# A change to a kernel

A Trainium2 kernel in Tile. Each change is traced through the code before it is run; then its result is given, and at the end why.

## The inputs

From the reference program:

~~~python
D_MODEL = 1024
BATCH = 1
SEQ = 2048
DEPTH = 1
DEC_BATCH = 1
DEC_SEQ = 64
PAST_LEN = 256
CHUNK = 64
Q_BLOCK = 128
MLA_HEADS = 8
MLA_NOPE = 64
MLA_ROPE = 32
MLA_QK = MLA_NOPE + MLA_ROPE
MLA_V = 64
MLA_Q_RANK = 384
MLA_KV_RANK = 256
ROPE_THETA = 10000.0
GLA_HEADS = 4
GLA_DK = 64
GLA_DV = 128
GLA_GATE_RANK = 16
GLA_TAU = 16.0
MIX_WIDTH = MLA_HEADS * MLA_V + GLA_HEADS * GLA_DV
FFN_DIM = 2816
CONV_W = 3
EPS = 1e-6
COL_SIZES = (MLA_Q_RANK, MLA_KV_RANK, MLA_ROPE, GLA_HEADS * GLA_DK, GLA_HEADS * GLA_DK,
             GLA_HEADS * GLA_DV, GLA_GATE_RANK, GLA_HEADS * GLA_DV)
IN_COLS = (MLA_Q_RANK + MLA_KV_RANK + MLA_ROPE + 2 * GLA_HEADS * GLA_DK
           + GLA_HEADS * GLA_DV + GLA_GATE_RANK + GLA_HEADS * GLA_DV)
kernel_name = 'hybrid_mla_gla_convffn_stream_step'
_drawn_inputs = setup_inputs
def setup_inputs(seed: int = 0) -> dict:
    key = jax.random.key(seed)
    ks = list(jax.random.split(key, 32))
    def nrm(i, shape, s=1.0):
        return jax.random.normal(ks[i], shape, jnp.float32) * s
    def gain(i, n):
        return 1.0 + nrm(i, (DEPTH, n), 0.02)
    return {
        'x_prompt': nrm(0, (BATCH, SEQ, D_MODEL)),
        'x_sample': nrm(1, (DEC_BATCH, DEC_SEQ, D_MODEL)),
        'c_prompt': nrm(2, (BATCH, D_MODEL)),
        'c_sample': nrm(3, (DEC_BATCH, D_MODEL)),
        'cache_ckv': nrm(4, (DEPTH, DEC_BATCH, PAST_LEN, MLA_KV_RANK)),
        'cache_kpe': nrm(5, (DEPTH, DEC_BATCH, PAST_LEN, MLA_ROPE)),
        'state_gla': nrm(6, (DEPTH, DEC_BATCH, GLA_HEADS, GLA_DK, GLA_DV)),
        'state_ffn_conv': nrm(7, (DEPTH, DEC_BATCH, CONV_W - 1, FFN_DIM)),
        'w_ada': nrm(8, (DEPTH, D_MODEL, 6 * D_MODEL), 0.5 * D_MODEL ** -0.5),
        'b_ada': nrm(9, (DEPTH, 6 * D_MODEL), 0.02),
        'g_norm1': gain(10, D_MODEL),
        'w_in': nrm(11, (DEPTH, D_MODEL, IN_COLS), D_MODEL ** -0.5),
        'g_qa': gain(12, MLA_Q_RANK),
        'w_uq': nrm(13, (DEPTH, MLA_Q_RANK, MLA_HEADS * MLA_QK), MLA_Q_RANK ** -0.5),
        'g_qn': gain(14, MLA_QK),
        'g_kva': gain(15, MLA_KV_RANK),
        'w_ukv': nrm(16, (DEPTH, MLA_KV_RANK, MLA_HEADS * (MLA_NOPE + MLA_V)), MLA_KV_RANK ** -0.5),
        'g_kn': gain(17, MLA_QK),
        'w_a2': nrm(18, (DEPTH, GLA_GATE_RANK, GLA_HEADS * GLA_DK), GLA_GATE_RANK ** -0.5),
        'b_a2': nrm(19, (DEPTH, GLA_HEADS * GLA_DK), 0.1),
        'g_gla': gain(20, GLA_DV),
        'w_out': nrm(21, (DEPTH, MIX_WIDTH, D_MODEL), MIX_WIDTH ** -0.5),
        'g_norm2': gain(22, D_MODEL),
        'w_up': nrm(23, (DEPTH, D_MODEL, 2 * FFN_DIM), D_MODEL ** -0.5),
        'w_conv': nrm(24, (DEPTH, CONV_W, FFN_DIM), CONV_W ** -0.5),
        'b_conv': nrm(25, (DEPTH, FFN_DIM), 0.02),
        'w_down': nrm(26, (DEPTH, FFN_DIM, D_MODEL), FFN_DIM ** -0.5),
    }
def setup_inputs(seed=0):
    import zlib
    import numpy as np
    out = dict(_drawn_inputs(seed))
    spreads = {}
    factors = {'cache_ckv': 3.493,
     'cache_kpe': 6.719,
     'g_qa': 8.0,
     'w_uq': 3.264,
     'g_qn': 8.0,
     'g_kva': 3.025,
     'g_kn': 8.0,
     'g_gla': 8.0,
     'g_norm2': 2.818,
     'b_conv': 8.0}
    for name, (base, spread) in spreads.items():
        noise = np.random.default_rng([zlib.crc32(name.encode()), seed]).standard_normal(out[name].shape)
        drawn = base * np.exp(spread * noise) if base else spread * noise
        out[name] = __import__('jax').numpy.asarray(drawn.astype(out[name].dtype))
    for name, factor in factors.items():
        out[name] = (out[name] * factor).astype(out[name].dtype)
    return out
~~~

## The kernel

This version passes the check below. Parts that the changes do not touch are left out, as marked.

~~~python
from contextlib import ExitStack
import numpy as np
import concourse.bacc as _bacc
import concourse.bass as bass
import concourse.tile as tile
from concourse import mybir
from concourse._compat import with_exitstack
from concourse.bass_utils import run_bass_kernel_spmd as _run
F32 = mybir.dt.float32
F32R = mybir.dt.float32r
BF16 = mybir.dt.bfloat16
U8 = mybir.dt.uint8
# ... lines 13 to 16 left out
DRAM = bass.MemoryType.DRAM
P = 128
D = 1024
KD = D // P
SEQ = 2048
SMP = 64
PAST = 256
NT = SEQ // P
TOK = SEQ + SMP
KEYS = SEQ + PAST + SMP
NKT = 19
HM = 8
NOPE = 64
ROPE = 32
QK = NOPE + ROPE
# ... lines 32 to 35 left out
GDV = 128
GR = 16
FF = 2816
NF = FF // P
EPS = 1e-6
SCALE = QK ** -0.5
C_KV = QR
C_GQ = QR + KVR + ROPE
C_GV = C_GQ + 512
C_LR = C_GV + 512
IN_COLS = C_LR + GR + 512
# ... lines 47 to 53 stand in the diff
def kernel_body(
    ctx: ExitStack,
    tc: tile.TileContext,
    x_prompt, x_sample, c_prompt, c_sample, cache_ckv, cache_kpe, state_gla, state_ffn_conv,
    w_ada, b_ada, g_norm1, w_in, g_qa, w_uq, g_qn, g_kva, w_ukv, g_kn, w_a2, b_a2, g_gla,
    w_out, g_norm2, w_up, w_conv, b_conv, w_down,
    c_ident, c_fold, c_rope, c_sums, c_masks, c_hide,
    y_prompt, y_sample, ckv_prompt, kpe_prompt, gla_prompt, conv_prompt,
    ckv_sample, kpe_sample, gla_sample, conv_sample,
):
    nc = tc.nc
    V, S, G, T, Q = nc.vector, nc.scalar, nc.gpsimd, nc.tensor, nc.sync
    cst = ctx.enter_context(tc.tile_pool(name="cst", bufs=1))
    dr = ctx.enter_context(tc.tile_pool(name="dr", bufs=1, space=DRAM))
    ps = ctx.enter_context(tc.tile_pool(name="ps", bufs=8, space=PSUM))
    sm = ctx.enter_context(tc.tile_pool(name="sm", bufs=4))
# ... lines 70 to 73 left out
    def split(hi, lo, src, hi_eng="act", lo_eng=None):
        if hi_eng == "act":
            S.copy(hi, src)
        else:
            V.tensor_copy(hi, src)
        (lo_eng or V).tensor_tensor(lo, src, hi.bitcast(F32), op=ALU.subtract)
    def mm3(out, lhs, rhs, first, last):
        pairs = ((lhs[0], rhs[0]), (lhs[0], rhs[1]), (lhs[1], rhs[0]))
        for i, (a, b) in enumerate(pairs):
            T.matmul(out, a, b, start=first and i == 0, stop=last and i == 2)
    def rsqrt(dst, src, scale, bias, n, w):
        m = sm.tile([P, w], F32, tag=f"ms{w}", name="ms")
        V.tensor_scalar(m[:n], src, scale, bias, op0=ALU.mult, op1=ALU.add)
        G.tensor_tensor(dst, m[:n], mhalf[:n, :w], op=ALU.pow)
    ident = const([P, P], "ident")
    Q.dma_start(ident, c_ident)
    mhalf = const([P, 8], "mhalf")
    G.memset(mhalf, -0.5)
    hT_d = [dr.tile([P, KD, P if t < NT else SMP], F32, tag=f"hTd{t}", name=f"hT_d{t}") for t in range(NT + 1)]
    qT_d = dr.tile([HM, QK, TOK], F32, tag="qTd", name="qT_d")
    kT_d = dr.tile([HM, QK, KEYS], F32, tag="kTd", name="kT_d")
# ... lines 95 to 101 stand in the diff
    c_0 = ExitStack()
    rows = [c_0.enter_context(tc.tile_pool(name="r0", bufs=1)).tile([16, P], F32, tag="rows0", name="rows0")]
    as_rows = lambda a: a.rearrange("o (k p) -> (o k) p", p=P)
    cols = const([P, 37], "cols")
    def rows_to_cols(i):
        n, c0 = ((16, 0), (21, 16))[i]
        pt = bank()
        T.transpose(pt[:, :n], rows[i], ident[:n, :n])
        V.tensor_copy(cols[:, c0:c0 + n], pt[:, :n])
    Q.dma_start(rows[0][0:8], as_rows(c_prompt))
    Q.dma_start(rows[0][8:16], as_rows(c_sample))
    rows_to_cols(0)
    c_0.close()
    cs = const([P, KD, 2], "cs")
# ... lines 116 to 127 left out
    def gains(pool):
        rows.append(pool.tile([21, P], F32, tag="rows1", name="rows1", bufs=1))
        V.memset(rows[1], 0.0)
        Q.dma_start(rows[1][0:8], as_rows(g_norm1))
        Q.dma_start(rows[1][8:16], as_rows(g_norm2))
        Q.dma_start(rows[1][16:19], as_rows(g_qa))
        Q.dma_start(rows[1][19:20, :NOPE], g_qn[:, :NOPE])
        Q.dma_start(rows[1][20:21, :NOPE], g_kn[:, :NOPE])
# ... lines 136 to 139 left out
        V.scalar_tensor_tensor(gqk_col[:NOPE], cols[:NOPE, 35:36], SCALE, cols[:NOPE, 36:37],
                               op0=ALU.mult, op1=ALU.mult)
        yield
    mod_a = [const([P, KD, 2], f"mod_a{i}") for i in range(2)]
    mod_b = [const([P, KD, 2], f"mod_b{i}") for i in range(2)]
# ... lines 145 to 152 left out
    def ada_rows(pool, ci, po, bb):
        mod, half = divmod(ci, 2)
        row = pool.tile([2, 512], F32, tag="ada_r", name="ada_r", bufs=2)
        V.tensor_tensor(row, po[:2, :], bb, op=ALU.add)
# ... lines 157 to 165 left out
        ks = slice(half * 4, half * 4 + 4)
        if is_scale:
            gcol = cols[:, 16 + 8 * i + half * 4:16 + 8 * i + half * 4 + 4]
            for s in range(2):
                V.scalar_tensor_tensor(mod_a[i][:, ks, s], src[:, :, s], 1.0, gcol, op0=ALU.add, op1=ALU.mult)
        else:
            V.tensor_copy(mod_b[i][:, ks, :], src)
    def ada_first(pool, mod):
        bbs = [ada_bias(pool, 2 * mod + i) for i in range(2)]
        ws = []
        for k in range(KD):
            w = stage(pool)
            Q.dma_start(w, w_ada[k * P:(k + 1) * P, mod * D:(mod + 1) * D])
            ws.append(w)
        yield
        po = [bank(), bank()]
        for k in range(KD):
            for i in range(2):
                T.matmul(po[i][:2, :], cs[:, k, :], ws[k][:, i * 512:(i + 1) * 512], start=k == 0, stop=k == KD - 1)
# ... lines 185 to 189 left out
        run(*gens_)
    def stage(pool):
        return pool.tile([P, D], F32, tag="wst", name="wst", bufs=10)
    def ada_later(pool, cis):
        for ci in cis:
            bb = ada_bias(pool, ci)
            acc_ = [pool.tile([P, 512], F32, tag=f"ada_acc{s}", name=f"ada_acc{s}") for s in range(2)]
            for k in range(KD):
                w = ada_w(pool, ci, k, 4)
                for s in range(2):
                    if k == 0:
                        V.tensor_scalar(acc_[s], w, cs[:, k, s:s + 1], None, op0=ALU.mult)
                    else:
                        V.scalar_tensor_tensor(acc_[s], w, cs[:, k, s:s + 1], acc_[s], op0=ALU.mult, op1=ALU.add)
# ... lines 204 to 207 left out
            for s in range(2):
                parts = [pool.tile([P, 512], F32R, tag="wst", name=f"ada_p{i}", bufs=4) for i in range(2)]
                split(*parts, acc_[s], lo_eng=G)
# ... lines 211 to 214 left out
    def run(*gens):
        for g in gens:
            for _ in g:
                pass
    def norm_rows(pool, x, n, bufs=1):
        junk = pool.tile([P, D], BF16, tag="junk", name="junk", bufs=1)
# ... lines 221 to 223 left out
        rsqrt(r[:n], ss[:n], 1.0 / D, EPS, n, 1)
        xn = pool.tile([P, D], F32, tag="xn", name="xn", bufs=bufs)
        V.tensor_scalar(xn[:n], x[:n], r[:n], None, op0=ALU.mult)
        return xn
    def modulate_T(xn, n, i, seq, hT):
        for half in range(2):
# ... lines 230 to 233 left out
            for j in range(4):
                k = half * 4 + j
                a, b = mod_a[i][:, k, seq:seq + 1], mod_b[i][:, k, seq:seq + 1]
                if j % 2:
                    S.activation(hT[:, k, :n], pt[:, j * n:(j + 1) * n], AF.Identity, scale=a, bias=b)
                else:
                    V.tensor_scalar(hT[:, k, :n], pt[:, j * n:(j + 1) * n], a, b, op0=ALU.mult, op1=ALU.add)
    c_g = ctx.enter_context(ExitStack())
    G_COLS = ((1024, 272), (0, 512), (512, 512), (1296, 256))
    w_g = {}
    def alloc_wg(pool, c, ks):
        w = G_COLS[c][1]
        for i in range(2):
            t_ = pool.tile([P, len(ks), w], F32R, tag=f"w_g{c}_{ks[0]}_{i}", name=f"w_g{c}_{ks[0]}_{i}")
            for j, k in enumerate(ks):
                w_g[c, k, i] = t_[:, j]
    def load_wg(pool, c, k, bufs):
        c0, w = G_COLS[c]
        s = pool.tile([P, 512], F32, tag="wst", name="wst", bufs=bufs)
        Q.dma_start(s[:, :w], w_in[k * P:(k + 1) * P, C_GQ + c0:C_GQ + c0 + w])
        split(w_g[c, k, 0], w_g[c, k, 1], s[:, :w])
    b_ = {}
    wh = None
    def gla_tile(t, n, seq, src, pos0, tok0):
        hT = wh.tile([P, KD, P], F32, tag="hT", name="hT")
        Q.dma_start(hT[:, :, :n], hT_d[t])
        hs = [wh.tile([P, KD, P], F32R, tag=f"hs{i}", name=f"hs{i}", bufs=2) for i in range(2)]
        split(hs[0][:, :, :n], hs[1][:, :, :n], hT[:, :, :n])
        yield "load"
        pr = {}
        def proj(c, k0, k1):
            c0, w = G_COLS[c]
            if k0 == 0:
                pr[c] = bank()
            for k in range(k0, k1):
                mm3(pr[c][:n, :w], [hs[i][:, k, :n] for i in range(2)],
                    [w_g[c, k, i] for i in range(2)], k == 0, k == KD - 1)
        proj(0, 0, KD)
# ... lines 272 to 274 left out
        S.copy(lr[:n], plr[:n, :GR])
        og = b_.get("wk", wh).tile([P, 512], F32, tag="og", name="og")
# ... lines 277 to 279 left out
        for k in range(0, KD, 4):
# ... lines 281 to 284 left out
        wk = b_["wk"]
# ... lines 286 to 288 left out
        S.copy(lT[:GR, :n], pt[:GR, :n])
        proj(1, 4, KD)
# ... lines 291 to 294 left out
        S.copy(qk[:n, 256:], pr[1][:n, 256:])
# ... lines 296 to 300 left out
        V.scalar_tensor_tensor(lg[:n], pz[:n, :256], 0.0, az[:n], op0=ALU.min, op1=ALU.subtract)
        lgs = [wk.tile([P, 256], F32R, tag=f"lgs{i}", name=f"lgs{i}") for i in range(2)]
        split(lgs[0][:n], lgs[1][:n], lg[:n])
        dp = wk.tile([P, 256], F32, tag="lg", name="dp")
        G.tensor_tensor(dp[:n], qk[:n, :256], qk[:n, 256:], op=ALU.mult)
# ... lines 306 to 309 left out
        def values(k):
            proj(2, k, k + 2)
            if k == KD - 2:
                S.copy(v[:n], pr[2][:n])
        ahead = KD if t < NT else AHEAD
# ... lines 315 to 323 left out
        V.tensor_reduce(diag[:n], dp[:n].rearrange("n (h e) -> n h e", e=GDK), axis=AX.X, op=ALU.add)
        state = b_["st"][seq]
        a_sb = b_["att"][2 if seq else t % 2]
# ... lines 327 to 336 left out
        def blocks(l, a, two):
            return a.rearrange("p h (b two w) -> p h two b w", two=2, w=LEVELS[l])[:, :, two]
        levels = [l for l in range(7) if 2 * LEVELS[l] <= n]
        for l in levels:
            V.tensor_tensor(blocks(l, ke[:, :, l, :n], 0), blocks(l, e[:, :, l + 1, :n], 0),
                            blocks(l, qkT[:, 2:4, :n], 0), op=ALU.mult)
            for r in range(2):
                rs = slice(r * 64, r * 64 + 64)
                V.tensor_tensor(qe[rs, l, :, r, :n // 2].rearrange("p h (b w) -> p h b w", w=LEVELS[l]),
                                blocks(l, e[rs, :, l + 1, :n], 1), blocks(l, qkT[rs, 0:2, :n], 1), op=ALU.mult)
        V.tensor_tensor(q0[:, :, :n], e[:, :, 0, :n], qkT[:, 0:2, :n], op=ALU.mult)
        V.tensor_tensor(kl7[:, :, :n], e[:, :, 8, :n], qkT[:, 2:4, :n], op=ALU.mult)
# ... lines 349 to 357 left out
        gate = sg.rearrange("p (h e) -> p h e", e=GDV)
# ... lines 359 to 431 left out
    with ExitStack() as c1:
        w1 = c1.enter_context(tc.tile_pool(name="w1", bufs=1))
        st = c1.enter_context(tc.tile_pool(name="st1", bufs=2))
        wk = c1.enter_context(tc.tile_pool(name="wk1", bufs=1))
        c_u = c1.enter_context(ExitStack())
        wu = c_u.enter_context(tc.tile_pool(name="wu", bufs=1))
# ... lines 438 to 468 left out
        def keys(ckv, kpe, n, tab, kt):
# ... lines 470 to 503 left out
            ks = wk.tile([P, HM, QK], F32, tag="ks", name="ks")
# ... lines 505 to 594 left out
        with tc.tile_pool(name="st0", bufs=2, side="right") as st0:
# ... lines 596 to 681 left out
    def after_projections():
        nonlocal wr
        wr = c_r.enter_context(tc.tile_pool(name="wr", bufs=2, side="right"))
        for i in range(2):
            kk0.append(wr.tile([QK + 4, KEYS], F32R, tag=f"kk0_{i}", name=f"kk0_{i}", bufs=1))
            qq0.append(wr.tile([QK + 4, 512], F32R, tag=f"qq0_{i}", name=f"qq0_{i}", bufs=1))
        hide = []
        for i in range(2):
            hide.append(wr.tile([QK + 4, 512], F32, tag="qkst", name="hide", bufs=2))
# ... lines 691 to 697 left out
        head0.append(0)
        head0.append(load_q(0, 1536, 512))
# ... lines 700 to 702 left out
    def load_head(h):
# ... lines 704 to 709 left out
        for c0 in range(0, KEYS, 512):
            w = min(512, KEYS - c0)
            s = wr.tile([QK, 512], F32, tag="qkst", name="qkst", bufs=2)
            Q.dma_start(s[:, :w], kT_d[h, :, c0:c0 + w])
            split(kk[0][:QK, c0:c0 + w], kk[1][:, c0:c0 + w], s[:, :w], "dve", V if h == 0 else G)
            yield
        for p, j0, j1 in ((P, 0, 6), (P, 6, 12), (P, 12, NKT - 1), (64, NKT - 1, NKT)):
            V.tensor_copy(vv[:p, j0:j1, :64], sv[:p, j0:j1])
            G.tensor_tensor(vv[:p, j0:j1, 64:], sv[:p, j0:j1], vv[:p, j0:j1, :64].bitcast(F32), op=ALU.subtract)
            yield
    def load_q(h, tok0, w):
# ... lines 721 to 724 left out
        split(qq[0][:QK, :w], qq[1][:, :w], s[:, :w], "dve", G)
# ... lines 726 to 729 left out
    def unit(h, kk, vv, tok0, nq, qn, key0, widths, masked):
# ... lines 731 to 736 left out
        def scores(i, c):
            w = widths[i]
            nt = -(-w // P)
            cuts = [min(w, P * ((nt * j) // nch)) for j in range(nch)] + [w]
# ... lines 741 to 747 left out
            ks = [kk[j][:QK, key0 + a:key0 + b] for j in range(2)]
            rows = QK + 4 if masked and c == nch - 1 else QK
            T.matmul(po[:qn, :b - a], qq[0][:rows, i * qn:(i + 1) * qn], kk[0][:rows, key0 + a:key0 + b],
                     start=True, stop=False)
            T.matmul(po[:qn, :b - a], qs[0], ks[1], start=False, stop=False)
            T.matmul(po[:qn, :b - a], qs[1], ks[0], start=False, stop=True)
# ... lines 754 to 759 left out
            def expo(j):
# ... lines 761 to 763 left out
                box["p", i].append((a, b, pr))
                S.activation(pr[:qn, :b - a], box["s", i, j][:qn, :b - a], AF.Exp, bias=nb,
                             accum_out=ls[:qn, i, j:j + 1])
            exps.extend(lambda j=j: expo(j) for j in range(nch))
        def turn(j):
            kn = min(P, wmax - j * P)
            i0 = next(i for i in range(nq) if widths[i] > j * P)
            cs_ = slice(i0 * qn, nq * qn)
# ... lines 772 to 776 left out
            split(pp[0][:kn, cs_], pp[1][:kn, cs_], pt[:kn, cs_])
            box["t", j] = (kn, cs_, pp)
            for i in range(nq):
                for a, b, _ in box["p", i]:
# ... lines 781 to 793 left out
        def close():
            oT = wk.tile([P, 512], F32, tag="oT", name="oT", bufs=1)
            S.copy(oT[:, :nq * qn], box["o"][:, :nq * qn])
            l = sm.tile([P, 4], F32, tag="l", name="l")
            V.tensor_reduce(l[:qn, :nq], ls[:qn, :nq, :nch], axis=AX.X, op=ALU.add)
            rl = sm.tile([P, 4], F32, tag="rl", name="rl")
            V.reciprocal(rl[:qn, :nq], l[:qn, :nq])
            box["c"] = oT, rl
        def finish():
# ... lines 803 to 807 left out
            V.tensor_tensor(ob[:qn, :nq], pf[:qn, :nq * 64].rearrange("p (i e) -> p i e", e=64),
                            rl[:qn, :nq].unsqueeze(2).to_broadcast([qn, nq, 64]), op=ALU.mult)
            Q.dma_start(mix_d[tok0 // 512][:, h * 64:(h + 1) * 64].rearrange("(i p) e -> p i e", p=qn),
                        ob[:qn, :nq])
        return ([lambda i=i, c=c: scores(i, c) for i in range(nq) for c in range(nch)],
                [lambda j=j: step(j) for j in range(nk + SKEW)], close, finish)
    units = []
    for h in range(HM):
        for g in (3, 0, 4, 2, 1):
            if g < 4:
                units.append((h, g * 512, 4, P, 0, [(4 * g + i + 1) * P for i in range(4)], True))
            else:
                units.append((h, SEQ, 1, SMP, SEQ, [PAST + SMP], False))
    def stream_scores():
        more_ = iter(())
        n_sc = 0
        nxt_ = unit(0, *heads[0], *units[0][1:])
        for u, spec in enumerate(units):
            sc, *va = nxt_
            h = spec[0]
            if u % 5 == 0 and h + 1 < HM:
                run(more_)
                more_ = load_head(h + 1)
                next(more_)
            if u % 5 == 2:
                s = wk.tile([P, D], F32, tag="wst", name="wst", bufs=1)
                Q.dma_start(s, w_out[h * P:(h + 1) * P])
                split(*w_o[h], s, lo_eng=G)
# ... lines 836 to 838 left out
            for j, f in enumerate(sc):
# ... lines 840 to 845 left out
                if j == len(sc) - 1:
                    exps[-1] = lambda f=exps[-1], v=(spec, va): (f(), ready.append(v))
# ... lines 848 to 851 left out
    def stream_values():
        late = []
        while True:
            while not ready:
                if late:
                    late[0][0] -= 1
                    if late[0][0] <= 0:
                        late.pop(0)[1]()
                yield None
            spec, (va, close, finish) = ready.pop(0)
            open_[0] = True
            cost = spec[2] * spec[3] * max(spec[5]) / len(va) / 512 / P * 0.86
            for f in va:
                f()
                for e in late:
                    e[0] -= 1
                if late and late[0][0] <= 0:
                    late.pop(0)[1]()
                yield cost
            open_[0] = False
            close()
            late.append([2, finish])
# ... lines 874 to 876 left out
    with ExitStack() as c2:
        wx = c2.enter_context(tc.tile_pool(name="wx", bufs=1))
# ... lines 879 to 886 left out
        wk = c2.enter_context(tc.tile_pool(name="wk2", bufs=1))
        for i in range(3):
            V.memset(att[i], 0.0)
        G.memset(ke, 0.0)
        G.memset(qe, 0.0)
# ... lines 892 to 896 left out
        b_.update(wk=wk, att=att, e=e, ke=ke, kl7=kl7, qe=qe, q0=q0, st=(st_p, st_s))
        gens = gla
        ada = ada_later(wk, range(4, 12))
        for t in range(len(tiles) + 1):
            g = gens[t] if t < len(tiles) else iter(())
            prev = gens[t - 1] if t else iter(())
            nxt = gens[t + 1] if t + 1 < len(tiles) else iter(())
# ... lines 904 to 908 left out
            if t == len(tiles):
                fill = lambda: step(tail.pop(0)) if tail else None
            step(prev)
            fill()
            step(nxt)
            step(ada)
            for _ in range(2):
                if t:
                    step(g)
                step(prev)
                fill()
            step(g)
            step(prev)
            fill()
            for _ in range(4):
                if t != NT or _ < AHEAD // 2:
                    step(g)
                step(prev)
                fill()
                step(ada) if _ % 2 else None
            step(g)
            step(prev)
            step(g)
            if t == NT:
                for _ in range(AHEAD, KD, 2):
                    step(g)
                c_g.close()
                first_head = after_projections()
                tail = [first_head if c == "h" else s_steps for c in TAIL]
        run(first_head, ada)
        for hh in range(2):
            Q.dma_start(gla_prompt.rearrange("(r q) d e -> q d r e", q=2)[hh], st_p[hh * 64:hh * 64 + 64])
            Q.dma_start(gla_sample.rearrange("(r q) d e -> q d r e", q=2)[hh], st_s[hh * 64:hh * 64 + 64])
# ... lines 942 to 954 stand in the diff
        mT = [wk.tile([P, KD, P], F32R, tag=f"mT{i}", name=f"mT{i}", bufs=2) for i in range(2)]
        for half in range(2):
            pt = bank()
            for j in range(4):
                k = half * 4 + j
                T.transpose(pt[:, j * n:(j + 1) * n], mx[:n, k * P:(k + 1) * P], ident[:n, :n])
            hs_ = slice(half * 4, half * 4 + 4)
            split(mT[0][:, hs_, :n], mT[1][:, hs_, :n], pt[:, :4 * n].rearrange("p (j t) -> p j t", t=n))
        yield "mT"
        po = [bank(), bank()]
        for k in range(KD):
            for c in range(2):
# ... lines 967 to 978 stand in the diff
        comb = wk.tile([P, 8, 4, 64], F32, tag="comb", name="comb", bufs=1)
        for kh in range(2):
            pt = bank()
            for j in range(4):
                k = kh * 4 + j
                T.transpose(pt[:, j * n:(j + 1) * n], xn[:n, k * P:(k + 1) * P], ident[:n, :n])
            for j in range(4):
                k = kh * 4 + j
                a, b = mod_a[1][:, k, seq:seq + 1], mod_b[1][:, k, seq:seq + 1]
                dst = comb[:, kh:kh + 3:2, j, :hn]
                v = pt[:, j * n:(j + 1) * n].rearrange("p (y c) -> p y c", y=2)
                if j % 2:
                    S.activation(dst, v, AF.Identity, scale=a, bias=b)
                else:
                    V.tensor_scalar(dst, v, a, b, op0=ALU.mult, op1=ALU.add)
        c_ = lambda s: comb[:, s, :, :hn]
        G.tensor_tensor(c_(4), c_(2), c_(0), op=ALU.subtract)
# ... lines 996 to 1010 stand in the diff
        c3.enter_context(tc.manual_schedule(engines={mybir.EngineType.PE,mybir.EngineType.Activation}))
        more = True
        while more:
            blocked = exps and alive[0] >= NPR
            if not blocked and (ta * 0.86 / 0.64 <= tb + LEAD or not ready and not open_[0]):
                d = next(s_steps, None)
                more = d is not None
                ta += d or 0.0
            else:
                tb += next(v_steps) or 0.0
        next(outs[0])
        for _ in range(2):
            while next(v_steps) is not None:
                pass
            for _ in range(8):
# ... lines 1026 to 1049 stand in the diff
        return [fw.tile(list(shape), F32R, tag=f"{tag}{i}", name=f"{tag}{i}", bufs=bufs) for i in range(2)]
    def block_sum(raw, n):
        a11, a12, a21, a22 = raw["a"][:, :4], raw["a"][:, 4:], raw["g"][:, :4], raw["g"][:, 4:]
        raw[n] = s = fw.tile([P, 4, P], F32, tag="sraw", name="sraw", bufs=4)
        x, y, op = {5: (a21, a22, ALU.add), 6: (raw.get(5), a11, ALU.subtract),
                    7: (a11, a21, ALU.subtract), 3: (a12, raw.get(6), ALU.subtract)}[n]
        G.tensor_tensor(s, x, y, op=op)
# ... lines 1057 to 1110 stand in the diff
        def parts(a, y, off, nt, smp):
            np_, hp_ = nt * P, nt * 64
            out = [(slice(0, hp_), a[:, off:off + np_].rearrange("p (t y c) -> p t y c", y=2, c=64)[:, :, y])]
            if smp:
                o = off + np_ + 2 + 32 * y
                out.append((slice(hp_, hp_ + 32), a[:, o:o + 32].unsqueeze(1)))
            return out
        def cols3(a, s):
# ... lines 1119 to 1124 stand in the diff
            mm = 12 * (cols_ / 2.4 + 13) / 1000
            o = {}
            w_next = {}
            seq = [1, 6, 2, 5, "d", 3, "d", 7, "d", 4] + ["d"] * 8
            end, t = {}, base
            def product(m, s, bank_of, first):
                if first:
                    o[bank_of] = bank()
                b = o[bank_of]
                for k in range(4):
                    for i, j in ((0, 0), (0, 1), (1, 0)):
                        T.matmul(b[:, :cols_], w[m][i][:, k], h2[m][j][:, k, :cols_],
# ... lines 1137 to 1139 left out
            for x in seq:
                if x == "d":
                    if behind:
                        t = behind.pop(0)(t)
                    elif n == 0:
                        t += 1.0
                else:
                    at(t, product, x, 0, *where[x])
                    t = end[x] = t + mm
            after = t
            behind.clear()
            def keep(name, b):
                o[name] = wk.tile([P, HW], F32, tag=name, name=name)
                S.copy(o[name][:, :cols_], o[b][:, :cols_])
            def add_bank(b):
                V.tensor_tensor(o["m1"][:, :cols_], o["m1"][:, :cols_], o[b][:, :cols_], op=ALU.add)
            def sum_kept(a, b):
                G.tensor_tensor(o[a][:, :cols_], o[a][:, :cols_], o[b][:, :cols_], op=ALU.add)
            def border():
# ... lines 1159 to 1163 left out
                if smp:
                    V.tensor_copy(a[:, nt * P + 2:nt * P + 4], hist[:, :, f])
            def first_half():
                for s, v in parts(o["a"], 0, 2, nt, smp):
                    S.copy(v, cols3(o["b1"], s))
            def second_half():
                for s, v in parts(o["a"], 1, 2, nt, smp):
                    V.tensor_tensor(v, cols3(o["m1"], s), cols3(o["b5"], s), op=ALU.add)
            def border_out():
                e = nt * P
                V.tensor_copy(halo[:, f, :] if t0 + nt < NT else cout[0][:, :, f], o["a"][:, e:e + 2])
                if smp:
                    V.tensor_copy(cout[1][:, :, f], o["a"][:, tot:tot + 2])
            col = lambda j: fcol[:, j, f:f + 1]
# ... lines 1178 to 1180 left out
            def tap(j):
                v = o["cv"][:, :tot]
                V.scalar_tensor_tensor(v, o["a"][:, j:j + tot], col(j), v, op0=ALU.mult, op1=ALU.add)
            def gelu():
                S.activation(o["cv"][:, :tot], o["cv"][:, :tot], AF.Gelu_apprx_tanh)
            def gated(y, name, eng):
                for s, v in parts(o["cv"], y, 0, nt, smp):
                    eng.tensor_tensor(v, v, cols3(o[name], s), op=ALU.mult)
            def u_hi():
                o["u"] = [wk.tile([P, 768], F32R, tag=f"u{i}", name=f"u{i}") for i in range(2)]
                S.copy(o["u"][0][:, :tot], o["cv"][:, :tot])
            def lo(out, src, eng):
                eng.tensor_tensor(out[1], src, out[0].bitcast(F32), op=ALU.subtract)
            def u_lo():
                u = o["u"]
                V.tensor_tensor(u[1][:, :tot], o["cv"][:, :tot], u[0][:, :tot].bitcast(F32), op=ALU.subtract)
            at(base + .5, border)
            at(end[1] + .1, keep, "m1", "b1")
            at(end[6] + .1, add_bank, "b6")
            at(end[2] + .1, first_half)
            at(end[5] + .1, keep, "m5", "b5")
            at(end[3] + .1, second_half)
            at(end[3] + .9, tap0)
            at(end[3] + .95, border_out)
            at(end[3] + 2.7, tap, 1)
            at(end[3] + 3.7, tap, 2)
            at(end[3] + 4.8, gelu)
            at(end[7] + .1, keep, "m7", "b7")
            at(end[7] + .6, sum_kept, "m7", "m1")
            at(end[7] + 1.7, sum_kept, "m5", "m7")
            at(max(end[7] + 2.8, end[3] + 5.7), gated, 1, "m5", G)
            at(end[4] + .1, add_bank, "b7")
            at(end[4] + .65, gated, 0, "m1", V)
            at(after + .1, u_hi)
            at(after + 1.3, u_lo)
# ... lines 1216 to 1227 stand in the diff
                    at(end[6] + 2.1 + 1.3 * i, block_sum, raw, m)
                def hi(m):
                    w_next[m] = two(f"wu{m}_")
                    S.copy(w_next[m][0], block(raw, m))
                delay = {1: .6, 6: .2, 2: .6, 5: .6, 3: 1.8, 7: 2.1, 4: .2}
                for m, _ in PRODUCTS:
                    g = m in (3, 5, 6, 7)
                    late = {7: max(end[7] + 3.7, end[3] + 6.6), 4: after + 3.7}.get(m, end[m] + delay[m] + .6)
# ... lines 1236 to 1274 stand in the diff
                            T.matmul(po[c][:rows_], o["u"][a][:, c0:c0 + rows_],
                                     o["wd"][b][:, c * 512:(c + 1) * 512], start=a + b == 0, stop=a == 1)
                def add():
                    o["acc", i] = acc[i]
# ... lines 1279 to 1319 stand in the diff
                T.transpose(pt[:2 * NF, :P], cout[s].rearrange("p j f -> p (j f)"), ident)
                ob = wk.tile([P, 768], F32, tag="cv", name="ob")
                V.tensor_copy(ob[:2 * NF, :P], pt[:2 * NF, :P])
                Q.dma_start(dst.rearrange("j (f p) -> (j f) p", p=P), ob[:2 * NF, :P])
        base += 4.0
        for i, d in enumerate(behind):
            if i == 2:
                at(base + .01, conv_state)
            base = d(base)
        c8.enter_context(tc.manual_schedule(engines={
            mybir.EngineType.PE, mybir.EngineType.Activation, mybir.EngineType.DVE, mybir.EngineType.Pool}))
        for _, _, fn, args in sorted(events, key=lambda e: e[:2]):
            fn(*args)
    c7.close()
    c5.close()
# ... lines 1335 to 1358 left out
OUTS = {
    "y_prompt": (SEQ, D), "y_sample": (SMP, D), "ckv_prompt": (SEQ, KVR), "kpe_prompt": (SEQ, ROPE),
    "gla_prompt": (GH, GDK, GDV), "conv_prompt": (2, FF), "ckv_sample": (SMP, KVR), "kpe_sample": (SMP, ROPE),
    "gla_sample": (GH, GDK, GDV), "conv_sample": (2, FF),
# ... lines 1363 to 1373 left out
def _arrays(inputs):
    out = {}
    for n, a in inputs.items():
# ... lines 1377 to 1379 left out
        elif n in ("cache_ckv", "cache_kpe", "state_gla", "state_ffn_conv"):
# ... lines 1381 to 1385 left out
def kernel(**inputs):
    arrays = _arrays(inputs)
    nc = _build(arrays)
    res = _run(nc, [arrays], core_ids=[0]).results[0]
    lead = {"y_prompt": 1, "y_sample": 1}
    return tuple(np.asarray(res[n]).reshape((1,) * lead.get(n, 2) + OUTS[n]) for n in OUTS)
~~~

## The check

Each version is built for the chip and then run in the instruction-level simulator with its race detector on. The run must end, and the outputs must be finite and agree with the reference within bounds. A version can fail by a data race, a semaphore race, a deadlock, NaN or inf, wrong values, a read of memory that it has not written, or a refusal by the build. The simulator fills memory that was never written with NaN and refuses most reads of bytes that still belong to an earlier tile. Tile gives a tile its slot at its first write; tiles of one tag take their slots in the order in which the code first writes them, while other ready work may be reordered; a deadlock over slots is found when the kernel is built.

## Change 1, to the kernel above

~~~diff
--- before.py
+++ after.py
@@ -47,7 +47,7 @@
 LEVELS = (64, 32, 16, 8, 4, 2, 1)
 AHEAD = 2
 TAIL = 'hhhsshss'
-PASSES = ((0, 4, True), (4, 6, False), (10, 6, False))
+PASSES = ((0, 6, False), (6, 6, False), (12, 4, True))
 HW = 384
 PRODUCTS = ((1, 0), (6, 5), (2, 1), (5, 4), (3, 3), (7, 6), (4, 7))
 @with_exitstack
@@ -95,7 +95,7 @@
     v_d = dr.tile([HM, P, NKT, 64], F32, tag="vd", name="v_d")
     mix_d = [dr.tile([512 if g < 4 else SMP, D], F32, tag=f"mixd{g}", name=f"mix_d{g}") for g in range(5)]
     x1_d = dr.tile([TOK, D], F32, tag="x1d", name="x1_d")
-    comb_d = [dr.tile([P, 8, 4, 64], F32, tag=f"combd{t}", name=f"comb_d{t}") for t in range(4, NT)]
+    comb_d = [dr.tile([P, 8, 4, 64 * nt + 32 * smp], F32, tag=f"combd{t}", name=f"comb_d{t}") for t, nt, smp in PASSES[1:]]
     gate_d = dr.tile([2, 2, D], F32, tag="gated", name="gate_d")
     tiles = [(t, P, 0, x_prompt[t * P:(t + 1) * P], t * P, t * P) for t in range(NT)]
     tiles.append((NT, SMP, 1, x_sample, PAST, SEQ))
@@ -942,13 +942,13 @@
     c4 = ctx.enter_context(ExitStack())
     w3 = c4.enter_context(tc.tile_pool(name="w3", bufs=1))
     w_o = [[w3.tile([P, D], F32R, tag=f"w_o{i}_{k}", name=f"w_o{i}_{k}") for i in range(2)] for k in range(KD)]
-    gt, wk4, h2 = {}, None, {}
+    gt, wk4, wk4b, h2 = {}, None, None, {}
     def out_tile(t, n, seq, src, pos0, tok0):
         mx = w3.tile([P, D], F32, tag="mx", name="mx", bufs=1)
         Q.dma_start(mx[:n], mix_d[tok0 // 512][tok0 % 512:tok0 % 512 + n])
         yield "load"
         wk = wk4
-        if t in (0, 4, NT):
+        if t in (0, NT):
             gt[seq] = gate_rows(wk, 0, seq, "gate")
         x = wk.tile([P, D], F32, tag="x", name="x", bufs=1)
         Q.dma_start(x[:n], src)
@@ -967,12 +967,14 @@
                 mm3(po[c][:n], [mT[i][:, k, :n] for i in range(2)],
                     [w_o[k][i][:, c * 512:(c + 1) * 512] for i in range(2)], k == 0, k == KD - 1)
         yield "proj"
+        wk = wk4b
         x1 = wk.tile([P, D], F32, tag="x1", name="x1", bufs=1)
         for c in range(2):
             cc = slice(c * 512, (c + 1) * 512)
             V.tensor_tensor(x1[:n, cc], po[c][:n], gt[seq][:n, cc], op=ALU.mult)
         V.tensor_tensor(x1[:n], x1[:n], x[:n], op=ALU.add)
         Q.dma_start(x1_d[tok0:tok0 + n], x1[:n])
+        yield "res"
         xn = norm_rows(wk, x1, n)
         yield "norm"
         hn = n // 2
@@ -996,15 +998,15 @@
         G.tensor_tensor(c_(5), c_(3), c_(4), op=ALU.subtract)
         G.tensor_tensor(c_(6), c_(3), c_(2), op=ALU.subtract)
         G.tensor_tensor(c_(7), c_(1), c_(5), op=ALU.subtract)
-        if t < 4 or seq:
-            c0 = 64 * (4 if seq else t)
+        p = [t < t_ + nt_ + smp_ for t_, nt_, smp_ in PASSES].index(True)
+        c0 = 64 * (t - PASSES[p][0])
+        if p == 0:
             for m, s in PRODUCTS:
                 split(h2[m][0][:, :, c0:c0 + hn], h2[m][1][:, :, c0:c0 + hn], c_(s), lo_eng=G if m > 4 else V)
         else:
-            Q.dma_start(comb_d[t - 4], comb)
+            Q.dma_start(comb_d[p - 1][:, :, :, c0:c0 + hn], comb[:, :, :, :hn])
         yield "done"
-    otiles = tiles[:4] + tiles[NT:] + tiles[4:NT]
-    outs = [out_tile(*ti) for ti in otiles]
+    outs = [out_tile(*ti) for ti in tiles]
     with ExitStack() as c3:
         wk = c3.enter_context(tc.tile_pool(name="wk3", bufs=2))
         LEAD = 12.0
@@ -1026,24 +1028,27 @@
                 next(v_steps)
     c_r.close()
     c5 = ctx.enter_context(ExitStack())
-    hp = c5.enter_context(tc.tile_pool(name="hp", bufs=1, side="right"))
+    hp = c5.enter_context(tc.tile_pool(name="hp", bufs=1, side="right", reuse_waits="tile"))
+    fc = c5.enter_context(tc.tile_pool(name="fc", bufs=1, side="right", reuse_waits="tile"))
+    fcol = fc.tile([P, 4, NF], F32, tag="fcol", name="fcol")
+    hist = fc.tile([P, 2, NF], F32, tag="hist", name="hist")
     def moving(m):
         h2[m] = [hp.tile([P, 4, HW], F32R, tag=f"h2_{m}_{i}", name=f"h2_{m}_{i}") for i in range(2)]
     for m, s in PRODUCTS:
         moving(m)
-    def gate_rows(pool, g, s, tag):
-        o = pool.tile([P, D], F32, tag=tag, name="gate", bufs=1)
+    def gate_rows(pool, g, s, tag, bufs=1):
+        o = pool.tile([P, D], F32, tag=tag, name="gate", bufs=bufs)
         Q.dma_start(o, gate_d[g, s:s + 1].partition_broadcast(P))
         return o
     c7 = ctx.enter_context(ExitStack())
-    fw = fcol = hist = None
+    fw = None
     g2 = []
     def load_rows(f):
         s = fw.tile([P, D], F32, tag="fst", name="fst", bufs=4)
         Q.dma_start(s, w_down[f * P:(f + 1) * P])
         return s
-    def load_cols(c0):
-        s = fw.tile([P, KD, P], F32, tag="fst", name="fst", bufs=4)
+    def load_cols(c0, pool=None, bufs=4):
+        s = (pool or fw).tile([P, KD, P], F32, tag="fst", name="fst", bufs=bufs)
         Q.dma_start(s, w_up[:, c0:c0 + P].rearrange("(k p) f -> p k f", p=P))
         return s
     def two(tag, shape=(P, 4, P), bufs=1):
@@ -1057,54 +1062,61 @@
     def block(raw, m):
         return {1: lambda: raw["a"][:, :4], 2: lambda: raw["a"][:, 4:], 4: lambda: raw["g"][:, 4:]}.get(
             m, lambda: raw[m])()
-    def ffn_start():
-        nonlocal fw, fcol, hist
-        c4.close()
-        fw = c7.enter_context(tc.tile_pool(name="fw", bufs=1))
-        fcol = fw.tile([P, 4, NF], F32, tag="fcol", name="fcol")
-        hist = fw.tile([P, 2, NF], F32, tag="hist", name="hist")
-        fr = fw.tile([4 * NF, P], F32, tag="sraw", name="fr", bufs=4)
+    def conv_rows(pool):
+        fr = pool.tile([4 * NF, P], F32, tag="fr", name="fr")
         Q.dma_start(fr[:3 * NF], w_conv.rearrange("j (f p) -> (j f) p", p=P))
         Q.dma_start(fr[3 * NF:], b_conv.rearrange("j (f p) -> (j f) p", p=P))
-        fh = fw.tile([4 * NF, P], F32, tag="sraw", name="fh", bufs=4)
+        fh = pool.tile([4 * NF, P], F32, tag="fh", name="fh")
         Q.dma_start(fh[:2 * NF], state_ffn_conv.rearrange("j (f p) -> (j f) p", p=P))
-        yield
         for src, dst, n in ((fr, fcol, 4 * NF), (fh, hist, 2 * NF)):
             pt = bank()
             T.transpose(pt[:, :n], src[:n], ident[:n, :n])
             V.tensor_copy(dst.rearrange("p j f -> p (j f)"), pt[:, :n])
-    with ExitStack() as c6:
-        wk = wk4 = c6.enter_context(tc.tile_pool(name="wk4", bufs=2, side="right"))
-        next(outs[0])
-        for t in range(len(tiles) + 1):
-            g = outs[t] if t < len(tiles) else iter(())
-            prev = outs[t - 1] if t else iter(())
-            nxt = outs[t + 1] if t + 1 < len(tiles) else iter(())
-            next(nxt, None)
-            next(g, None)
-            if t == 0:
-                next(g)
-            if t == len(tiles) - 1:
-                start = ffn_start()
-                next(start)
-                raws = [{"a": load_cols(i * P), "g": load_cols(FF + i * P)} for i in range(2)]
-                for m in (5, 6, 7, 3):
-                    block_sum(raws[0], m)
-            next(prev, None)
-            next(nxt, None)
-            if t == len(tiles):
-                run(start)
-                w_f = {}
-                for m, s in PRODUCTS:
-                    w_f[m] = two(f"wu{m}_")
-                    split(*w_f[m], block(raws[0], m), lo_eng=G if m in (3, 5, 6, 7) else V)
-            next(prev, None)
+    c6, c6a = ctx.enter_context(ExitStack()), ctx.enter_context(ExitStack())
+    w0 = c6.enter_context(tc.tile_pool(name="w0", bufs=1, side="right", reuse_waits="tile"))
+    wk4b = c6.enter_context(tc.tile_pool(name="wk4b", bufs=1, side="right", reuse_waits="tile"))
+    wk = wk4 = c6a.enter_context(tc.tile_pool(name="wk4", bufs=2, side="right", reuse_waits="tile"))
+    next(outs[0])
+    for t in range(len(tiles)):
+        g = outs[t]
+        prev = outs[t - 1] if t else iter(())
+        nxt = outs[t + 1] if t + 1 < len(tiles) else iter(())
+        next(nxt, None)
+        next(g, None)
+        if t == 0:
+            next(g)
+        if t == 4:
+            conv_rows(w0)
+        if t == len(tiles) - 4:
+            raws = [{"a": load_cols(0, w0, 2), "g": load_cols(FF, w0, 2)}]
+        if t == len(tiles) - 1:
+            next(g)
+            c6a.close()
+            c4.close()
+            fw = c7.enter_context(tc.tile_pool(name="fw", bufs=1, reuse_waits="tile"))
+            raws.append({"a": load_cols(P), "g": load_cols(FF + P)})
+            for m in (5, 6, 7, 3):
+                block_sum(raws[0], m)
+            w_f = {}
+            for m, s in PRODUCTS:
+                w_f[m] = two(f"wu{m}_")
+                split(*w_f[m], block(raws[0], m), lo_eng=G if m in (3, 5, 6, 7) else V)
+        next(prev, None)
+        next(prev, None)
+        next(nxt, None)
+        next(prev, None)
     with ExitStack() as c8:
-        wk = c8.enter_context(tc.tile_pool(name="wk5", bufs=1))
+        wk = c8.enter_context(tc.tile_pool(name="wk5", bufs=1, reuse_waits="tile"))
+        ac = None
+        def open_acc():
+            nonlocal ac
+            c6.close()
+            ac = c8.enter_context(tc.tile_pool(name="ac", bufs=1, reuse_waits="tile"))
         halo = wk.tile([P, NF, 2], F32, tag="halo", name="halo")
         cout = [wk.tile([P, 2, NF], F32, tag=f"cout{s}", name=f"cout{s}") for s in range(2)]
-        acc = []
-        steps = [(p, f) for p in range(len(PASSES)) for f in range(NF)]
+        acc = {}
+        steps = [(p, f if p % 2 == 0 else NF - 1 - f) for p in range(len(PASSES)) for f in range(NF)]
+        wd_kept = None
         events = []
         def at(t, fn, *args):
             events.append((t, len(events), fn, args))
@@ -1119,6 +1131,7 @@
             return a[:, s].rearrange("p (t c) -> p t c", c=min(s.stop - s.start, 64))
         def slot(n, base, w, raw, raw_next, behind):
             p, f = steps[n]
+            first_f, last_f = n % NF == 0, n % NF == NF - 1
             t0, nt, smp = PASSES[p]
             cols_ = nt * 64 + (32 if smp else 0)
             tot = nt * P + (SMP + 2 if smp else 0)
@@ -1216,12 +1229,20 @@
             def rows():
                 o["sd"] = load_rows(f)
             def rows_hi():
-                o["wd"] = two("wd", (P, D))
+                nonlocal wd_kept
+                o["wd"] = wd_kept = two("wd", (P, D))
                 S.copy(o["wd"][0], o["sd"])
-            at(base + 2, rows)
-            at(after + 1.0, rows_hi)
-            at(after + 2.5, lambda: lo(o["wd"], o["sd"], V))
-            if raw is not None:
+            def rows_kept():
+                o["wd"] = wd_kept
+            if first_f and n:
+                at(base + 2, rows_kept)
+            else:
+                at(base + 2, rows)
+                at(after + 1.0, rows_hi)
+                at(after + 2.5, lambda: lo(o["wd"], o["sd"], V))
+            if raw is None:
+                w_next = w
+            else:
                 for i, m in enumerate((5, 6)):
                     at(base + .5 + 1.3 * i, block_sum, raw, m)
                 for i, m in enumerate((7, 3)):
@@ -1236,39 +1257,35 @@
                     at(end[m] + delay[m], hi, m)
                     at(late, lambda m=m, g=g: lo(w_next[m], block(raw, m), G if g else V))
             if raw_next is not None:
-                g_ = (f + 2) % NF
+                g_ = steps[n + 2][1]
                 def load_next(k):
                     raw_next[k] = load_cols(g_ * P + (FF if k == "g" else 0))
                 at(end[2] + 2.5, load_next, "a")
                 at(after - 1, load_next, "g")
-            if f == NF - 1 and p + 1 < len(PASSES):
+            if last_f and p + 1 < len(PASSES):
+                w1 = 64 * PASSES[p + 1][1] + 32 * PASSES[p + 1][2]
+                there = base
+                def fetch(m, s):
+                    moving(m)
+                    Q.dma_start(h2[m][1].bitcast(F32)[:, :, :w1], comb_d[p][:, s])
+                def half_hi(m, ks):
+                    S.copy(h2[m][0][:, ks, :w1], h2[m][1].bitcast(F32)[:, ks, :w1])
+                def half_lo(m, ks, eng):
+                    h, l = h2[m][0][:, ks, :w1], h2[m][1][:, ks, :w1]
+                    eng.tensor_tensor(l, l.bitcast(F32), h.bitcast(F32), op=ALU.subtract)
                 for m, s in PRODUCTS:
-                    pieces = []
-                    def fetch(i, s=s, pieces=pieces):
-                        x = fw.tile([P, 2, 4, 64], F32, tag="h2st", name="h2st", bufs=4)
-                        for j in range(2):
-                            Q.dma_start(x[:, j], comb_d[PASSES[p + 1][0] - 4 + i + j][:, s])
-                        pieces.append(x)
-                    view = lambda a, i: a[:, :, i * 64:i * 64 + P].rearrange("p k (t c) -> p k t c", c=64)
-                    def piece_hi(i, m=m, pieces=pieces):
-                        if i == 0:
-                            moving(m)
-                        S.copy(view(h2[m][0], i), pieces[i // 2].rearrange("p t k c -> p k t c"))
-                    def piece_lo(i, m=m, pieces=pieces):
-                        (G if i == 4 else V).tensor_tensor(
-                            view(h2[m][1], i), pieces[i // 2].rearrange("p t k c -> p k t c"),
-                            view(h2[m][0], i).bitcast(F32), op=ALU.subtract)
-                    for i in range(0, 6, 2):
-                        at(end[m] - 4 + i / 2, fetch, i)
-                        at(end[m] + 1.2 + i / 2, piece_hi, i)
-                        at(end[m] + 2 + i / 2, piece_lo, i)
+                    there = max(there, end[m]) + 3.3
+                    at(end[m] + .1, fetch, m, s)
+                    for i in range(2):
+                        ks, eng = slice(2 * i, 2 * i + 2), G if m in (5, 6, 7) else V
+                        at(there + 1.5 + i, half_hi, m, ks)
+                        at(there + 2.6 + (2.0 if eng is G else 1.2) * i, half_lo, m, ks, eng)
             def down_tile(i, t):
                 rows_ = P if i < nt else SMP
                 c0 = i * P if i < nt else nt * P + 2
                 def products():
-                    if f == 0 and i == 0:
-                        acc.clear()
-                        acc.extend(wk.tile([P, D], F32, tag=f"acc{j}", name=f"acc{j}") for j in range(nt + smp))
+                    if first_f:
+                        acc[i] = ac.tile([P, D], F32, tag="acc", name="acc", bufs=8)
                     o["po", i] = po = [bank(), bank()]
                     for a, b in ((0, 0), (0, 1), (1, 0)):
                         for c in range(2):
@@ -1279,41 +1296,47 @@
                     for c in range(2):
                         cc = slice(c * 512, (c + 1) * 512)
                         x, y = acc[i][:rows_, cc], o["po", i][c][:rows_]
-                        if f == 0:
+                        if first_f:
                             S.copy(x, y)
                         else:
                             V.tensor_tensor(x, x, y, op=ALU.add)
                 at(t, products)
                 t += 6 * .232
                 at(t + .1, add)
-                if f == NF - 1:
+                if last_f:
                     tile_ = t0 + i if i < nt else NT
+                    last = n + 1 == len(steps)
+                    late = o.setdefault("late", t) + 5.5 * i + 1.6
                     def residual(c):
-                        if c == 0 and i in (0, nt):
-                            g2[:] = [gate_rows(fw, 1, int(i == nt), "gate")]
+                        if c == 0 and i == nt:
+                            g2[:] = [gate_rows(ac, 1, 1, "acc", 8)]
+                        elif c == 0 and n + 1 == NF and i == 0:
+                            g2[:] = [gate_rows(ac, 1, 0, "gate")]
                         o["gate", i] = g2[0]
-                        o["xs", i, c] = x = fw.tile([P, 512], F32, tag="xs", name="xs", bufs=2)
+                        o["xs", i, c] = x = ac.tile([P, 512], F32, tag="xs", name="xs", bufs=2)
                         Q.dma_start(x[:rows_], x1_d[tile_ * P:tile_ * P + rows_, c * 512:(c + 1) * 512])
-                    def gate_():
-                        a = o["acc", i][:rows_]
-                        (V if by_v else G).tensor_tensor(a, a, o["gate", i][:rows_], op=ALU.mult)
+                    def gate_(c):
+                        cc = slice(c * 512, (c + 1) * 512)
+                        a = o["acc", i][:rows_, cc]
+                        V.tensor_tensor(a, a, o["gate", i][:rows_, cc], op=ALU.mult)
                     def finish_(c):
                         cc = slice(c * 512, (c + 1) * 512)
                         a = o["acc", i][:rows_, cc]
-                        V.tensor_tensor(a, a, o["xs", i, c][:rows_], op=ALU.add)
+                        (V if last and i % 2 else G).tensor_tensor(a, a, o["xs", i, c][:rows_], op=ALU.add)
                         Q.dma_start((y_sample if i == nt else y_prompt[tile_ * P:tile_ * P + rows_])[:, cc], a)
-                    by_v = n + 1 == len(steps) or i % 2
                     for c in range(2):
-                        at(t - 1.5 + c * .5, residual, c)
-                        at(t + (2.5 if n + 1 == len(steps) else 4) + c * .1, finish_, c)
-                    at(t + 1.4, gate_)
+                        at(t - 1.5 + c * .5 if last else late - 4 + c, residual, c)
+                        at(t + 1.4 + c * .1 if last else late + 2.5 * c, gate_, c)
+                        at(t + 2.5 + c * .1 if last else late + 1 + 2.5 * c, finish_, c)
                 return t
             return after, w_next, [lambda t, i=i: down_tile(i, t) for i in range(nt + smp)]
         base, behind = 0.0, []
+        raws += [{} if n % NF else None for n in range(2, len(steps))] + [None] * 2
         for n in range(len(steps)):
-            raw = raws[n + 1] if n + 1 < len(steps) else None
-            raws.append({})
-            base, w_f, behind = slot(n, base, w_f, raw, raws[n + 2] if n + 2 < len(steps) else None, behind)
+            base, w_f, behind = slot(n, base, w_f, raws[n + 1], raws[n + 2], behind)
+        at(.1, next, outs[-1])
+        at(7.5, next, outs[-1])
+        at(13.0, open_acc)
         def conv_state():
             for s, dst in ((0, conv_prompt), (1, conv_sample)):
                 pt = bank()
~~~

### Trace

1. Hunks in order.
   - PASSES becomes ((0,6,no sample), (6,6,no), (12,4,sample)).
   - comb_d becomes one DRAM tensor per later pass, widths 384 and 288.
   - wk4b is declared. The gate row is loaded for t in (0, NT) only.
   - After "proj", `wk = wk4b`, so x1, the norm tiles and comb move there. A new `yield "res"` follows the x1 store.
   - h2 writes and comb_d stores are indexed by pass, and outs follow the order of tiles.
   - Pools hp, fc, w0, wk4b, wk4, fw, wk5 and ac take `reuse_waits="tile"`. fcol and hist move to fc, and ffn_start becomes conv_rows.
   - The output loop runs 17 trips and closes wk4 and w3 in trip 16. The last output tile finishes through events at .1 and 7.5.
   - slot: f runs back and forth, weights and wd are kept across a pass change, whole h2 pieces are fetched, acc moves to pool ac (8 slots), and the gate and finish steps are split by column halves.

2. Pass index. `p = [t < t_ + nt_ + smp_ ...].index(True)` tests limits 6, 12 and 17. t=5 gives p=0, c0=320; t=6 gives p=1, c0=0; t=11 gives p=1, c0=320; t=16 gives p=2, c0=256 with hn=32, ending at 288. The comb_d[1] width is 64*4+32=288. It closes exactly.

3. Weight order. 66 steps; raws gets 2 + 64 + 2 = 68 entries, so raws[n+2] at n=65 is raws[67]. Entries 22 and 44 are None. Steps 21 and 22 both have f=21, and 43 and 44 both have f=0, so `w_next = w` carries the right block. raws[23] is filled in slot 21 by load_next with f=20, and slot 22 sums it. Closed.

4. Kept down weights. Is `wd_kept` bound when slot 22 reads it at base+2? That base is slot 21's after, and rows_hi of slot 21 runs at after+1.0. Bound one unit earlier. Slot 23's `two("wd", ...)` runs after all of slot 22's down tiles, which sit in slot 23's "d" places (11 places, at most 6 tiles). Closed.

5. acc pool. open_acc runs at 13.0. Slot 0 has mm = 12*(384/2.4+13)/1000 = 2.08; seven products give 14.5, and 11 "d" places add 1.0 each, so after is about 25.5. The first acc tile is in slot 1. `ac` exists by then.

6. State of the output generators. The yields are load, mT, proj, res, norm, done. outs[t] is advanced twice as nxt in trip t-1 (load, mT), once as g in trip t (proj), and three times as prev in trip t+1 (res, norm, done). outs[0] is advanced once in c3 and once before the loop, then to proj and res in trip 0; the surplus prev call takes the default. For middle tiles, trip 9 takes outs[9] to proj, outs[8] to done and outs[10] to mT.

7. Trip 15: outs[16] reaches load, outs[15] reaches proj, outs[14] reaches res and norm, outs[16] reaches mT, outs[14] reaches done. During load to mT, outs[16] issues `gt[seq] = gate_rows(wk, 0, seq, "gate")` with seq=1 and `x = wk.tile(..., tag="x", name="x", bufs=1)` followed by its DMA. Both tags have one slot in wk4.

8. Trip 16: next(g) takes outs[16] to proj. Then, in the `t == len(tiles) - 1` branch, a second `next(g)` takes outs[16] to res, before any call on prev. outs[15] is still at proj. So the residual step of tile 16 is written ahead of that of tile 15. Does anything hold tile 15's residual earlier? The prev calls stand below the branch, so no.

9. Tags of the residual step: `x1 = wk.tile([P, D], F32, tag="x1", name="x1", bufs=1)` in wk4b. Code order of first writes is therefore x1 of 14, then of 16, then of 15. By the stated rule of Tile, x1 of 15 gets the slot only after x1 of 16 is released.

10. What x1 of 16 needs. Its first write is `V.tensor_tensor(x1[:n, cc], po[c][:n], gt[seq][:n, cc], op=ALU.mult)` with gt[1]. gt[1] shares the single "gate" slot with gt[0], so its DMA waits until the last reader of gt[0] is done. That reader is the residual step of tile 15, since seq=0 there. The following add reads x of 16, whose DMA waits for the single "x" slot, held by x of 15 until tile 15's `V.tensor_tensor(x1[:n], x1[:n], x[:n], op=ALU.add)`.

11. What tile 15's residual needs: the x1 slot, which x1 of 16 takes first and keeps through its store and norm_rows. The ring is: x1 of 16 waits for gt[1]; gt[1] waits for gt[0]'s release; that waits for the residual of 15; that waits for the x1 slot behind x1 of 16. The x tag closes a second ring through the same step.

12. Could reordering by the scheduler break it? Other ready work may move, but first writes within one tag keep code order, so x1 of 15 cannot overtake x1 of 16. In the earlier code the step after proj was taken by prev first: the old branch called `ffn_start`, not next(g), so tile 15's x1 came before tile 16's. In trips 0 to 15 of the new loop the order is also ascending: trip 15 writes x1 of 14, with x of 15 and gt[0] already loaded or waiting only on 14.

13. A possible second fault at the same place: `c6a.close()` runs while outs[15] has still to read its x and gt[0], both tiles of wk4. The last reads of `mx` and `w_o` are written by the mT and proj steps of tiles 15 and 16, so `c4.close()` alone is harmless. Whether the builder objects to reads from a closed pool, or reuses those bytes early, lies in builder behaviour that the printed lines do not show; it could turn the failure into a refusal or a stale read.

14. Remaining places. fetch puts comb_d fp32 into h2[m][1] through a bitcast view, so it is a plain DMA. half_hi copies it to h2[m][0], and half_lo subtracts in place, after half_hi in time (2.6 against 1.5, and 3.8 or 4.6 against 2.5). New GpSimd operands (finish_, half_lo) are SBUF tiles; the Trainium skill bars only PSUM from that engine. x1_d for tile 16 is stored before its late read. acc has 8 slots for 6 live tiles, plus a gate in the last pass with 5. No further fault stands out.

15. Weighing: the inverted residual order of tiles 16 and 15 makes a cycle over three one-slot tags on every schedule that respects code order within a tag. The closed-pool read is less certain in form. Such a slot cycle is found when the kernel is built, so the forecast is a deadlock.

Verdict before the run: it deadlocks (chance of passing: 6 in 100).

### Result

The version deadlocked.

~~~text
DeadlockException: Deadlock detected!
Tile gate_18693 (needed by I-18694, InstDMACopy from kernel.py::1041) is waiting for a slot of tag 'gate' (without tag= or offset=, a tile's tag is its name) of pool 'wk4' (bufs=1); all of that tag's slots are held by gate_16932.
Tile h2_1_1_23514 (needed by I-23515, InstDMACopy from kernel.py::1270) is waiting for a slot of tag 'h2_1_1' (without tag= or offset=, a tile's tag is its name) of pool 'hp' (bufs=1); all of that tag's slots are held by h2_1_1_16910.
Tile h2_6_1_23532 (needed by I-23533, InstDMACopy from kernel.py::1270) is waiting for a slot of tag 'h2_6_1' (without tag= or offset=, a tile's tag is its name) of pool 'hp' (bufs=1); all of that tag's slots are held by h2_6_1_16912.
Tile h2_2_1_23549 (needed by I-23550, InstDMACopy from kernel.py::1270) is waiting for a slot of tag 'h2_2_1' (without tag= or offset=, a tile's tag is its name) of pool 'hp' (bufs=1); all of that tag's slots are held by h2_2_1_16914.
Tile h2_5_1_23565 (needed by I-23566, InstDMACopy from kernel.py::1270) is waiting for a slot of tag 'h2_5_1' (without tag= or offset=, a tile's tag is its name) of pool 'hp' (bufs=1); all of that tag's slots are held by h2_5_1_16916.
Tile h2_3_1_23597 (needed by I-23598, InstDMACopy from kernel.py::1270) is waiting for a slot of tag 'h2_3_1' (without tag= or offset=, a tile's tag is its name) of pool 'hp' (bufs=1); all of that tag's slots are held by h2_3_1_16918.
Tile h2_7_1_23633 (needed by I-23634, InstDMACopy from kernel.py::1270) is waiting for a slot of tag 'h2_7_1' (without tag= or offset=, a tile's tag is its name) of pool 'hp' (bufs=1); all of that tag's slots are held by h2_7_1_16920.
Tile h2_4_1_23668 (needed by I-23669, InstDMACopy from kernel.py::1270) is waiting for a slot of tag 'h2_4_1' (without tag= or offset=, a tile's tag is its name) of pool 'hp' (bufs=1); all of that tag's slots are held by h2_4_1_16922.
[cut]
~~~

## Trying a fix

Step 8 found the fault. gate_18693 of `wk4` is tile 16's row; gate_16932 is gt[0], read by tile 15's residual, which `next(g)` puts behind tile 16's x1. The h2 waits, in the cut message, are downstream. The fix writes tile 15's residual and norm before that call.

~~~diff
--- before.py
+++ after.py
@@ -1091,4 +1091,6 @@
             raws = [{"a": load_cols(0, w0, 2), "g": load_cols(FF, w0, 2)}]
         if t == len(tiles) - 1:
+            next(prev)
+            next(prev)
             next(g)
             c6a.close()
~~~

The two calls take outs[15] to res and norm, so its x1 is first written and last read before x1 of 16. gt[0] and x of 15 are then released without waiting on tile 16, and every reader of `wk4` precedes its close. The later prev calls reach done and then their defaults. The risk left is a hidden second fault: the space of the new pools, or slot waits inside the manual schedule. Chance of passing: 80 in 100.

The patched version passed the check.

The run confirms that, with tile 15 taken to "norm" before the second `next(g)`, the build finds no slot cycle and the outputs agree; the patched version was not run on a chip. The patch cures the fault and keeps every part of the change. The second `next(prev)`, which places only the norm step, was not tested alone. Moving the whole branch below the `prev` calls would be another place to mend.

## Why change 1 failed

The rule that decides the case is the check's: tiles of one tag are first written in code order. A one-slot tag passes on only after its holder's last reader. If that reader waits behind a later tile in another one-slot tag, and the later tile's own first write waits for the first tag's slot, neither can ever run.

Before the change `otiles` put the sample fifth, ahead of tiles 4 to 15, and `if t in (0, 4, NT):` loaded the prompt's gate row again after it. The last-tile branch called `ffn_start` and advanced no output tile, so the residual steps were written in the order of that list.

On a chip. The build stops while the instructions are being ordered, so no program exists and nothing reaches a chip.

The trace in hindsight. Steps 8 to 11 decided it: the inverted residual order and the ring through "gate" and "x1", which the message confirms at the gate slot. The "x" ring of step 10 follows from the code but is not named in the printed part of the message.

Step 12 is wrong about the earlier code: there tile 15's x1 did not come before tile 16's, because `otiles = tiles[:4] + tiles[NT:] + tiles[4:NT]` placed the sample ahead of tile 4. What it says of the new loop does not depend on that.

Step 13's doubt rested on unseen builder behaviour. The patched version writes tile 15's residual ahead of `c6a.close()`, so it lacks that late read, and its run does not settle what the builder would do with one.

To carry over. When a change alters the order in which a generator pipeline's steps are written, list the first writes of each one-slot tag in code order and check that no later tile takes a tag's slot ahead of an earlier tile's step that needs the same slot and that frees another slot on which the later tile's write depends.
